# A change to a kernel

A Trainium2 kernel in Tile. Each change is traced through the code before it is run; then its result is given, and at the end why.

## The inputs

From the reference program:

~~~python
D_MODEL = 1024
BATCH = 1
SEQ = 2048
DEPTH = 1
CHUNK = 64
A_HEADS = 4
A_HEAD_DIM = 64
A_WIDTH = A_HEADS * A_HEAD_DIM
SGU_BLOCK = 128
B_WIDTH = 256
CONV_WIDTH = 31
C_HEADS = 8
C_HEAD_DIM = 64
C_WIDTH = C_HEADS * C_HEAD_DIM
DECAY_LORA = 64
ICLR_LORA = 64
MIX_WIDTH = A_WIDTH + B_WIDTH + C_WIDTH
PLE_DIM = 256
C_SHIFT_COLS = 3 * C_WIDTH + DECAY_LORA + ICLR_LORA
IN_COLS = 3 * A_WIDTH + 3 * B_WIDTH + C_SHIFT_COLS + C_WIDTH
RMS_EPS = 1e-6
LN_EPS = 1e-5
GN_EPS = 64e-5
DECAY_SCALE = math.exp(-0.5)
kernel_name = "hybrid_sgu_conformer_rwkv7_stream"
_drawn_inputs = setup_inputs
def setup_inputs(seed: int = 0) -> dict:
    key = jax.random.key(seed)
    ks = jax.random.split(key, 40)
    f32 = jnp.float32
    def nrm(k, shape, scale):
        return jax.random.normal(k, shape, f32) * scale
    def gain(k, shape):
        return 1.0 + 0.05 * jax.random.normal(k, shape, f32)
    L = DEPTH
    return {
        'x': nrm(ks[0], (BATCH, SEQ, D_MODEL), 1.0),
        'p': nrm(ks[1], (DEPTH, BATCH, SEQ, PLE_DIM), 1.0),
        'pre_norm_g': gain(ks[2], (L, D_MODEL)),
        'w_in': nrm(ks[3], (L, D_MODEL, IN_COLS), D_MODEL ** -0.5),
        'sgu_ln_g': gain(ks[4], (L, A_WIDTH)),
        'sgu_ln_b': nrm(ks[5], (L, A_WIDTH), 0.01),
        'sgu_w': nrm(ks[6], (L, A_HEADS, SGU_BLOCK, SGU_BLOCK), SGU_BLOCK ** -0.5),
        'sgu_b': 1.0 + nrm(ks[7], (L, A_HEADS, SGU_BLOCK), 0.1),
        'conv_w': nrm(ks[8], (L, CONV_WIDTH, B_WIDTH), CONV_WIDTH ** -0.5),
        'conv_b': nrm(ks[9], (L, B_WIDTH), 0.01),
        'conv_ln_g': gain(ks[10], (L, B_WIDTH)),
        'conv_ln_b': nrm(ks[11], (L, B_WIDTH), 0.01),
        'pw_w': nrm(ks[12], (L, B_WIDTH, B_WIDTH), B_WIDTH ** -0.5),
        'pw_b': nrm(ks[13], (L, B_WIDTH), 0.01),
        'shift_mu': jax.random.uniform(ks[14], (L, C_SHIFT_COLS), f32),
        'w0': nrm(ks[15], (L, C_WIDTH), 0.5),
        'w_up': nrm(ks[16], (L, DECAY_LORA, C_WIDTH), 0.5 * DECAY_LORA ** -0.5),
        'a0': nrm(ks[17], (L, C_WIDTH), 0.5),
        'a_up': nrm(ks[18], (L, ICLR_LORA, C_WIDTH), 0.5 * ICLR_LORA ** -0.5),
        'k_k': 0.85 + nrm(ks[19], (L, C_WIDTH), 0.05),
        'k_a': gain(ks[20], (L, C_WIDTH)),
        'r_k': nrm(ks[21], (L, C_HEADS, C_HEAD_DIM), 0.1),
        'lnx_g': gain(ks[22], (L, C_WIDTH)),
        'lnx_b': nrm(ks[23], (L, C_WIDTH), 0.01),
        'w_out': nrm(ks[24], (L, MIX_WIDTH, D_MODEL), MIX_WIDTH ** -0.5),
        'post_norm_g': gain(ks[25], (L, D_MODEL)),
        'ple_w': nrm(ks[26], (L, PLE_DIM, D_MODEL), PLE_DIM ** -0.5),
        'ple_gate_w': nrm(ks[27], (L, D_MODEL, D_MODEL), D_MODEL ** -0.5),
        'ple_gate_b': nrm(ks[28], (L, D_MODEL), 0.01),
    }
def setup_inputs(seed=0):
    import zlib
    import numpy as np
    out = dict(_drawn_inputs(seed))
    spreads = {}
    factors = {'sgu_ln_g': 4.287,
     'sgu_ln_b': 46.773,
     'conv_b': 8.0,
     'conv_ln_g': 4.609,
     'conv_ln_b': 59.558,
     'pw_b': 40.9,
     'k_k': 64.0,
     'lnx_b': 30.131,
     'ple_gate_b': 43.271,
     'sgu_b': 4.385,
     'w_up': 4.712,
     'k_a': 5.031,
     'lnx_g': 6.005}
    for name, (base, spread) in spreads.items():
        noise = np.random.default_rng([zlib.crc32(name.encode()), seed]).standard_normal(out[name].shape)
        drawn = base * np.exp(spread * noise) if base else spread * noise
        out[name] = __import__('jax').numpy.asarray(drawn.astype(out[name].dtype))
    for name, factor in factors.items():
        out[name] = (out[name] * factor).astype(out[name].dtype)
    return out
~~~

## The kernel

This version passes the check below. Parts that the changes do not touch are left out, as marked.

~~~python
import heapq
import math
from collections import defaultdict, deque
from contextlib import ExitStack
import concourse.bass as bass
import concourse.tile as tile
from concourse import mybir
from concourse.masks import make_identity
from concourse._compat import with_exitstack
F32 = mybir.dt.float32
F32R = mybir.dt.float32r
AF = mybir.ActivationFunctionType
ALU = mybir.AluOpType
AX = mybir.AxisListType
T = 2048
D = 1024
HT = 1024
DECAY = math.exp(-0.5)
RMS_EPS = 1e-6
LN_EPS = 1e-5
GN_EPS = 64e-5
V_PRE, V_MU, V_W0, V_A0, V_KK, V_KA, V_RK, V_LG, V_LB = 0, 8, 21, 25, 29, 33, 37, 41, 45
V_CB, V_CG, V_CBB, V_PB, V_SG, V_CW = 49, 51, 53, 55, 57, 59
V_N = 59 + 62
BUFS = {"L": 11, "mk": 7, "inv": 6, "w": 6, "jk": 1, "pg": 1, "ri": 1, "yc": 2, "yn": 1, "h": 2}
@with_exitstack
def hybrid_kernel(ctx, tc, x, x_t, w_in, vecs, wup, pw_w, sgu_wt, sgu_lnb, sgu_b,
                  w_out, post_g, p_t, ple_w, gate_w, gate_b, out):
    nc = tc.nc
    sb = ctx.enter_context(tc.tile_pool(name="sb", bufs=1))
    psp = ctx.enter_context(tc.tile_pool(name="ps", bufs=1, space=bass.MemoryType.PSUM))
    dr = ctx.enter_context(tc.tile_pool(name="dr", bufs=1, space=bass.MemoryType.DRAM))
    ab_s = dr.tile([4, 128, T], F32, name="ab_s")
    ar_s = dr.tile([32, 128, 4, 128], F32, name="ar_s")
    bk_s = dr.tile([32, 128, 4, 2, 64], F32, name="bk_s")
    v_s = dr.tile([T, 2, 4, 64], F32, name="v_s")
    bo_s = dr.tile([4, 128, T], F32, name="bo_s")
    sg_s = dr.tile([4, 128, T], F32, name="sg_s")
    mx_s = dr.tile([T, D], F32, name="mx_s")
    uid = [0]
    def nm(s):
        uid[0] += 1
        return f"{s}{uid[0]}"
    def new(tag, shape=(128, 1024), dt=F32):
        return sb.tile(list(shape), dt, tag=tag, bufs=BUFS[tag], name=nm(tag))
    def at(v):
        tc.cur_priority = int(v * 1000)
    def run(streams):
        heap = []
        for i, g in enumerate(streams):
            heapq.heappush(heap, (next(g), i, g))
        while heap:
            t, i, g = heapq.heappop(heap)
            at(t)
            try:
                heapq.heappush(heap, (next(g), i, g))
            except StopIteration:
                pass
    def zps():
        return psp.tile([128, 1024], F32, tag="z", bufs=2, name=nm("z"))
    def mps(shape=(128, 512), tag="m"):
        return psp.tile(list(shape), F32, tag=tag, bufs=2, name=nm(tag))
    epsr = sb.tile([128, 3], F32, name="epsr")
# ... lines 64 to 66 left out
    warm = sb.tile([128, 1], F32, name="warm")
    nc.scalar.activation(warm, epsr[:, 0:1], AF.Sqrt)
    ident = sb.tile([128, 128], F32, name="ident")
    make_identity(nc, ident)
    ones64 = sb.tile([128, 128], F32R, name="ones64")
    onesm = sb.tile([128, 128], F32R, name="onesm")
    mask = sb.tile([128, 128], F32, name="mask")
# ... lines 74 to 79 left out
    for lo in (0, 64):
# ... lines 81 to 89 left out
    unit = sb.tile([128, 60], F32, name="unit")
# ... lines 91 to 103 left out
    vc = sb.tile([128, V_N], F32, name="vc")
    nc.scalar.copy(vc, vps)
    om = sb.tile([128, 17], F32, name="om")
# ... lines 107 to 110 left out
    def col(i):
        return vc[:, i:i + 1]
# ... lines 113 to 142 left out
    zl = sb.tile([128, 13], F32, name="zl")
    halo = sb.tile([128, 2, 30], F32, name="halo")
    nc.gpsimd.memset(halo, 0.0)
    pc = sb.tile([128, 32, 4], F32, name="pc")
    def rstd(dst, src, scale, eps_col, n):
        nc.scalar.activation(dst, src, AF.Sqrt, scale=scale, bias=epsr[:, eps_col:eps_col + 1])
        nc.vector.reciprocal(dst, dst)
    def norm_h(g):
        xt = []
        if g == 0:
            for i in range(4):
# ... lines 154 to 158 left out
                rs = sb.tile([128, 2], F32, tag="rs1", bufs=2, name=nm("rs"))
# ... lines 160 to 165 left out
        ssq = sb.tile([128, 4], F32, tag="ssq", bufs=2, name=nm("ssq"))
# ... lines 167 to 170 left out
        rs = sb.tile([128, 4], F32, tag="rs", bufs=2, name=nm("rs"))
# ... lines 172 to 186 left out
    def parts(src, eng):
        hl = [new("mk", dt=F32R) for _ in range(2)]
        nc.scalar.copy(hl[0], src)
        eng.tensor_tensor(out=hl[1], in0=src, in1=hl[0], op=ALU.subtract)
        return hl
    def sums(ps, ones, hls, sl):
        n = 0
        for hl in hls:
            for t in hl:
                nc.tensor.matmul(ps, lhsT=ones, rhs=t[:, sl], start=(n == 0), stop=(n == 2 * len(hls) - 1))
                n += 1
    def recip(t):
        for g in range(4):
            nc.vector.reciprocal(t[:, g * 256:(g + 1) * 256], t[:, g * 256:(g + 1) * 256])
# ... lines 201 to 225 left out
    def load_w(*cts, tag="w"):
        wrs = [new(tag) for _ in cts]
        for wr, ct in zip(wrs, cts):
            nc.sync.dma_start(out=wr, in_=w_in[ct])
        r = []
        for wr in wrs:
            ws = [new("w", dt=F32R) for _ in range(2)]
            nc.scalar.copy(ws[0], wr)
            nc.gpsimd.tensor_tensor(out=ws[1], in0=wr, in1=ws[0], op=ALU.subtract)
            r.append(ws)
        return r if len(cts) > 1 else r[0]
    def gemm1(z, ws, h, g):
        n = 0
        for k in range(8):
            for a, b in ((0, 0), (0, 1), (1, 0)):
                nc.tensor.matmul(z[:, g * 512:(g + 1) * 512], lhsT=ws[a][:, k * 128:(k + 1) * 128],
                                 rhs=h[:, b, k, :], start=(n == 0), stop=(n == 23))
                n += 1
                yield 0.216
    def gemm(z, ws, h, g):
        for _ in gemm1(z, ws, h, g):
            pass
    def gemm_t(z, ws, h, first):
        def product(i, a, b, k, start, stop):
            nc.tensor.matmul(z[:, i * 256:(i + 1) * 256], lhsT=h[:, b, k, i * 128:(i + 1) * 128],
                             rhs=ws[k // 4][a][:, (k % 4) * 256:(k % 4 + 1) * 256], start=start, stop=stop)
        if first:
# ... lines 253 to 261 left out
    def shift(j, half, z, tag="L"):
        o = new(tag)
        nc.scalar.activation(o, z, AF.Identity, scale=om[:, j:j + 1])
        nc.vector.scalar_tensor_tensor(out=o[:, 1:], in0=z[:, :HT - 1], scalar=col(V_MU + j), in1=o[:, 1:],
                                       op0=ALU.mult, op1=ALU.add)
        if half == 1:
            nc.vector.scalar_tensor_tensor(out=o[:, 0:1], in0=zl[:, j:j + 1], scalar=col(V_MU + j),
                                           in1=o[:, 0:1], op0=ALU.mult, op1=ALU.add)
        else:
            nc.scalar.copy(zl[:, j:j + 1], z[:, HT - 1:HT])
        return o
    def ch(t):
        return t.rearrange("p (c s) -> p c s", s=64)
    ORDER = [2, 8, 3, 6, 24, 9, 7, 12, 16, 13, 20, 17, 21, 4, 14, 0, 18, 22, 15, 19, 5, 23, 1, 10, 11, 25, 26, 27, 28]
    NG = len(ORDER)
    NT = 6
    LORD = [2, 3] + [ct for ct in ORDER if ct not in (2, 3)]
    TG = {ct: i for i, ct in enumerate(ORDER)}
    W, Z, H, X = {}, {}, {}, {}
    XO = ((-1, -0.94, -0.92, -0.88, -0.86), (-0.84, -0.83, -0.82, -0.81, -0.8))
    def s_weights():
        for half in range(2):
            for n, ct in enumerate(LORD):
# ... lines 285 to 291 left out
                elif half == 0 or n < NG - NT + 2:
                    yield half * NG + n - 2.5
                    W[half, ct] = load_w(ct, tag="inv" if n == 2 else "w")
    def s_x():
        for half in range(2):
            b0 = half * (NG - 3.5)
            for g in range(2):
                ng = norm_h(2 * half + g)
                for t in XO[g]:
                    yield b0 + t
                    next(ng, None)
    def s_gemm():
        for half in range(2):
# ... lines 305 to 308 left out
            n = 0
            while n < (NG if half == 0 else NG - NT):
                two = half == 0 and n == NG - 2
                yield b0 + n
                cts = ORDER[n:n + 2] if two else ORDER[n:n + 1]
                for ct in cts:
                    Z[half, ct] = zps()
# ... lines 316 to 320 left out
                for g in range(2):
                    at(b0 + n + (g if two else 0))
                    for ct in cts:
                        gemm(Z[half, ct], W[half, ct], H[2 * half + g], g)
                n += len(cts)
    def s_lora(half, st):
# ... lines 327 to 329 left out
        at(b0 + TG[24] - 5)
        o = shift(12, half, zz, "mk")
        nc.scalar.activation(o[0:64, :], o[0:64, :], AF.Tanh)
        st["wa"] = []
        for j, tag in enumerate(("pg", "mk")):
            wa = new(tag, dt=F32R)
            hi, lo = slice(64 * j, 64 * j + 64), slice(64 - 64 * j, 128 - 64 * j)
            nc.scalar.copy(wa[hi], o[hi])
            nc.gpsimd.tensor_tensor(out=wa[lo], in0=o[hi], in1=wa[hi], op=ALU.subtract)
            st["wa"].append(wa)
    def s_conv(half, ct, st):
        b0 = half * NG
        yield b0 + TG[8 + ct] + 0.1
        at(b0 + TG[8 + ct] - 5)
        sg = new("mk")
        nc.scalar.activation(sg, Z[half, 8 + ct], AF.Sigmoid)
        yield b0 + TG[6 + ct] + 0.1
# ... lines 347 to 360 left out
    def s_prep(half, p, st):
# ... lines 362 to 365 left out
        sw = new("L", (128, 16, 65))
        ic = new("mk")
        nc.gpsimd.memset(sw[:, :, 0:1], 0.0)
        def lora(ps, j):
            sl, hi = slice(g * 512, (g + 1) * 512), slice(64 * j, 64 * j + 64)
            nc.tensor.matmul(ps, lhsT=wup_h[:, j, p * 128:(p + 1) * 128], rhs=wa[j][:, sl], start=True, stop=False)
            nc.tensor.matmul(ps, lhsT=wup_l[hi, p * 128:(p + 1) * 128], rhs=wa[j][hi, sl], start=False, stop=True)
        for g in range(2):
            lp = mps(tag="c")
            lora(lp, 0)
            nc.scalar.activation(sw[:, 8 * g:8 * g + 8, 1:65], lp.rearrange("p (c s) -> p c s", s=64),
                                 AF.Sigmoid, bias=col(V_W0 + p))
            lp = mps(tag="c")
            lora(lp, 1)
            nc.scalar.activation(ic[:, g * 512:(g + 1) * 512], lp, AF.Sigmoid, bias=col(V_A0 + p))
# ... lines 381 to 385 left out
        nc.scalar.activation(ep, ep, AF.Exp, scale=-DECAY)
        nc.scalar.copy(pc[:, 16 * half:16 * half + 16, p], ep[:, :, 64])
        yield b0 + TG[12 + p] + 0.1
        at(b0 + TG[12 + p] - 5)
# ... lines 390 to 393 left out
        yield b0 + TG[16 + p] + 0.0
        rn = new("mk")
        nc.scalar.activation(rn, ks_, AF.Square, scale=col(V_KK + p))
        hl = parts(rn, nc.gpsimd)
        for g in range(2):
            sp = mps()
            sums(sp, ones64, [hl], slice(g * 512, (g + 1) * 512))
            nc.vector.tensor_scalar(out=rn[:, g * 512:(g + 1) * 512], in0=sp, scalar1=1e-12, scalar2=None,
                                    op0=ALU.max)
        nc.scalar.activation(rn, rn, AF.Sqrt)
# ... lines 404 to 410 left out
        for g in range(2):
            ar = new("L", (128, 8, 128))
            c8 = slice(8 * g, 8 * g + 8)
            nc.vector.scalar_tensor_tensor(out=ar[:, :, 0:64], in0=ch(rn)[:, c8], scalar=-1.0,
                                           in1=ep[:, c8, 0:64], op0=ALU.mult, op1=ALU.mult)
            nc.vector.tensor_tensor(out=ar[:, :, 64:128], in0=ch(rs_)[:, c8], in1=ep[:, c8, 1:65], op=ALU.mult)
            c0 = 16 * half + 8 * g
            nc.sync.dma_start(out=ar_s[c0:c0 + 8, :, p, :].rearrange("c p s -> p c s"), in_=ar)
        nc.gpsimd.tensor_tensor(out=rn, in0=rn, in1=ic, op=ALU.mult)
        nc.scalar.activation(ic, ic, AF.Identity, scale=col(V_KA + p), bias=om[:, 13 + p:14 + p])
# ... lines 421 to 424 left out
        for par in range(2):
# ... lines 426 to 428 left out
            nc.sync.dma_start(out=dst[:, 1 - par], in_=ch(em)[lo:lo + 64])
        vt = new("mk")
        for g in range(2):
            tp = mps()
            for i in range(4):
                nc.tensor.transpose(tp[:, i * 128:(i + 1) * 128],
                                    vs_[:, g * 512 + i * 128:g * 512 + (i + 1) * 128], ident)
            nc.scalar.copy(vt[:, g * 512:(g + 1) * 512], tp)
        for par in range(2):
            nc.sync.dma_start(
# ... lines 439 to 444 left out
        for g in range(2):
            sp = mps()
            sl = slice(g * 512, (g + 1) * 512)
            sums(sp, ones64, [hl], sl)
            nc.vector.tensor_tensor(out=vs_[:, sl], in0=sp, in1=vs_[:, sl], op=ALU.mult)
        nc.sync.dma_start(out=bo_s[p, :, t0:t0 + HT], in_=vs_)
    def silu_c(half, p):
        sg = new("pg")
        nc.scalar.activation(sg, Z[half, 25 + p], AF.Silu)
        nc.sync.dma_start(out=sg_s[p, :, half * HT:half * HT + HT], in_=sg)
    def s_silu(half):
        for p in range(4):
            b = half * NG + TG[25 + p]
            yield b + 0.1
            at(b - 5)
            silu_c(half, p)
    def s_sgu(half, st):
        b0 = half * NG
        t0 = half * HT
        vn = [new("mk", (128, 4, 256)) for _ in range(2)]
        mv = sb.tile([128, 8, 2], F32, tag="mv", bufs=2, name=nm("mv"))
        for g in range(2):
# ... lines 467 to 469 left out
            rs2 = sb.tile([128, 4], F32, tag="rs2", bufs=2, name=nm("rs2"))
            for i in range(4):
                bst = sb.tile([128, 6], F32, tag="st", bufs=4, name=nm("st"))
# ... lines 473 to 478 left out
        for ct in range(2):
            yield b0 + TG[4 + ct] + 0.1
            at(b0 + TG[4 + ct] - 5)
            ga = new("mk")
            nc.scalar.activation(ga, Z[half, 4 + ct], AF.Silu)
            yield b0 + TG[ct] + 0.1
            at(b0 + TG[ct] - 5)
            nc.vector.tensor_tensor(out=ga, in0=Z[half, ct], in1=ga, op=ALU.mult)
            yield b0 + TG[ct] + 0.5
            oa = new("mk")
            for g in range(2):
                mp = mps((128, 4, 128))
                for b in range(4):
                    for e in range(2):
                        hd = 2 * ct + e
                        nc.tensor.matmul(mp[64 * e:64 * e + 64, b, :],
                                         lhsT=vn[g][:, b, hd * 64:hd * 64 + 64], rhs=swt[:, hd, :],
                                         start=True, stop=True)
                og = oa.rearrange("p (g b t) -> p g b t", g=2, t=128)[:, g]
                nc.vector.scalar_tensor_tensor(out=og, in0=mp, scalar=col(V_SG + ct),
# ... lines 499 to 502 left out
    def s_pw(half, st):
# ... lines 504 to 508 left out
        for g in range(2):
            sl = slice(g * 512, (g + 1) * 512)
            mp = mps()
            sums(mp, onesm, hls, sl)
            for ct in range(2):
# ... lines 514 to 516 left out
        for ct in range(2):
            sq = new("mk")
            nc.scalar.activation(sq, cv[ct], AF.Square)
            hls.append(parts(sq, nc.vector))
        rb = new("mk")
        for g in range(2):
            sl = slice(g * 512, (g + 1) * 512)
            vp = mps()
            sums(vp, onesm, hls, sl)
            nc.scalar.activation(rb[:, sl], vp, AF.Sqrt, bias=epsr[:, 1:2])
        yield b0 + NG - 7.0
        recip(rb)
        for ct in range(2):
            nc.vector.tensor_tensor(out=cv[ct], in0=cv[ct], in1=rb, op=ALU.mult)
            nc.scalar.activation(cv[ct], cv[ct], AF.Silu, scale=col(V_CG + ct), bias=col(V_CBB + ct))
        if half == 0:
            for ct in range(2):
                yield b0 + TG[10 + ct] + 0.1
                at(b0 + TG[10 + ct] - 5)
                pw_in(half, ct, st)
                for _ in pw_out(half, ct, st):
                    pass
    def pw_in(half, ct, st):
        st["gb", ct] = gb = new("pg")
        nc.scalar.activation(gb, Z[half, 10 + ct], AF.Silu)
    def pw_out(half, ct, st):
        gb = st["gb", ct]
        for g in range(2):
            sl = slice(g * 512, (g + 1) * 512)
            pp = mps(tag="c")
            for k in range(2):
                nc.tensor.matmul(pp, lhsT=pw_t[:, k, ct * 128:(ct + 1) * 128], rhs=st["cv", k][:, sl],
                                 start=(k == 0), stop=(k == 1))
                yield 0.86
            nc.vector.scalar_tensor_tensor(out=gb[:, sl], in0=pp, scalar=col(V_PB + ct), in1=gb[:, sl],
                                           op0=ALU.add, op1=ALU.mult)
        nc.sync.dma_start(out=ab_s[2 + ct, :, half * HT:half * HT + HT], in_=gb)
    S = []
    S += [s_weights(), s_x(), s_gemm(), s_silu(0), s_const()]
    for half in range(2):
        st = {}
        S += [s_lora(half, st), s_conv(half, 0, st), s_conv(half, 1, st)]
        S += [s_prep(half, p, st) for p in range(4)]
        S += [s_sgu(half, st), s_pw(half, st)]
    def split(dst_hi, dst_lo, src):
        nc.scalar.copy(dst_hi, src)
        nc.vector.tensor_tensor(out=dst_lo, in0=src, in1=dst_hi, op=ALU.subtract)
    run(S)
    P2 = 2 * NG - NT
    wo = []
    def load_wo(k):
        if k % 4 == 0:
            wo.append(new("h", (128, 2, 4, 1024), F32R))
        wr = new("w")
        nc.sync.dma_start(out=wr, in_=w_out[k * 128:(k + 1) * 128, :])
        nc.scalar.copy(wo[-1][:, 0, k % 4, :], wr)
        nc.vector.tensor_tensor(out=wo[-1][:, 1, k % 4, :], in0=wr, in1=wo[-1][:, 0, k % 4, :], op=ALU.subtract)
    def tail():
        cts = ORDER[NG - NT:]
        for n, ct in enumerate(cts[:-2]):
# ... lines 577 to 579 left out
            if ct < 12:
                pw_in(1, ct - 10, st)
                yield from pw_out(1, ct - 10, st)
            else:
                silu_c(1, ct - 25)
            if n + 2 < NT:
                W[1, cts[n + 2]] = load_w(cts[n + 2])
        for ct in cts[-2:]:
            Z[1, ct] = zps()
        for g in range(2):
            for ct in cts[-2:]:
                yield from gemm1(Z[1, ct], W[1, ct], H[2 + g], g)
                if g == 1:
                    silu_c(1, ct - 25)
            for k in range(4):
                load_wo(4 * g + k)
        pg.append(new("pg"))
        nc.sync.dma_start(out=pg[0], in_=post_g.partition_broadcast(128))
    fq = deque()
    now = [0]
    forced = defaultdict(list)
    def mix(gens, budget=0.0):
        f = now[0]
        used = owed = 0.0
        for g in gens:
            for c in g:
                used += c
                owed += MIX * c
                if owed > 0.4:
                    for c in pad(owed):
                        used += c
                        owed -= c
        for _ in pad(budget - used):
            pass
    def fill(budget):
        at(P2 + 0.4 * now[0])
        mix(forced.pop(now[0], []), budget)
        now[0] += 1
    def pad(t):
        f = now[0]
        while fq and t > 0 and fq[0][0] <= f:
            try:
                c = next(fq[0][1])
                t -= c
                yield c
            except StopIteration:
                fq.popleft()
    def wait(t):
        yield from pad(t)
    def hot():
        at(P2 + 0.4 * now[0] - 8)
    def load_chunk(u, s, i):
        if i == 0:
            u.update({"ar": [], "bt": [], "bk": [], "mk": []})
        c = 2 * s + i
        arbt = new("L", (128, 2, 4, 128))
# ... lines 636 to 639 left out
        nc.sync.dma_start(out=bk, in_=bk_s[c].rearrange("p q k s -> p q (k s)"))
        u["ar"].append(arbt[:, 0])
        u["bt"].append(arbt[:, 1])
        u["bk"].append(bk)
    def load_v(u, s):
        c = 2 * s
        uv2 = new("L", (128, 2, 2, 256))
        for par in range(2):
            lo = 64 * par
            if c == 0:
                nc.gpsimd.memset(uv2[lo:lo + 64, 0, par, :], 0.0)
            lo = 64 - lo
            for k in range(2):
                nc.sync.dma_start(out=uv2[lo:lo + 64, k, par, :],
                                  in_=v_s[(c + k) * 64:(c + k + 1) * 64, par].rearrange("t q d -> t (q d)"))
        u["uv"] = [uv2[:, 0], uv2[:, 1]]
    def scores(u, i, tag="m"):
        if i == 0:
            u["e"] = new("inv", (128, 4, 8, 32))
        gd = u["e"][:, 0]
        ar, bk, bt = u["ar"][i], u["bk"][i], u["bt"][i]
        mk = new("mk", (128, 2, 4, 128))
        u["mk"].append(mk)
        sp = [mps((128, 4, 128), t) for t in ("m", tag)]
        for par in range(2):
            lo = 64 * par
            for p in range(4):
                nc.tensor.matmul(sp[par][:, p, :], lhsT=bk[lo:lo + 64, p, :], rhs=ar[lo:lo + 64, p, :],
                                 start=True, stop=True)
                yield 0.27
        for par in range(2):
            nc.vector.tensor_tensor(out=mk[:, par], in0=sp[par],
                                    in1=mask.unsqueeze(1).to_broadcast([128, 4, 128]), op=ALU.mult)
        for q in range(4):
            par, s0 = q // 2, 32 * (q % 2)
            nc.scalar.copy(gd[32 * q:32 * q + 32, 4 * i:4 * i + 4, :], mk[32 * q:32 * q + 32, par, :, s0:s0 + 32])
        tp = mps((128, 4, 128))
        for p in range(4):
            nc.tensor.transpose(tp[:, p, :], bk[:, p, :], ident)
            yield 0.22
        nc.scalar.copy(bt, tp)
    def inverse(u, s):
        gd, tmp, td, tn = [u["e"][:, i] for i in range(4)]
        ml = new("inv", (128, 32, 32))
        nc.vector.transpose(out=ml.rearrange("l t s -> l (t s)"),
                            in_=gd.rearrange("p c t -> p t c").unsqueeze(2).to_broadcast([128, 32, 4, 8]))
        tl = gd
        nc.vector.tensor_copy(out=tl, in_=tinit)
        if s % 2 == 0:
            tts[0] = new("inv", (128, 2, 8, 64))
        u["tt"] = tt = tts[0][:, s % 2]
        for q in (1, 3):
            nc.gpsimd.memset(tt[32 * q:32 * q + 32, :, 0:32], 0.0)
        for i in range(2):
            for par in range(2):
                lo = 64 * par
                mk, ar = u["mk"][i], u["ar"][i]
                nc.gpsimd.tensor_copy(out=tt[lo:lo + 32, 4 * i:4 * i + 4, 32:64], in_=mk[lo:lo + 32, par, :, 32:64])
                nc.gpsimd.tensor_copy(out=mk[lo:lo + 64, par, :, 0:64], in_=ar[lo:lo + 64, :, 0:64])
        for m in range(31, 0, -1):
            j0 = m // 4
            nj = 8 - j0
            nc.vector.tensor_tensor(out=tmp[:, :nj, :m], in0=tl[:, j0:, m:m + 1].to_broadcast([128, nj, m]),
                                    in1=ml[:, m, :m].unsqueeze(1).to_broadcast([128, nj, m]), op=ALU.mult)
            nc.vector.tensor_tensor(out=tl[:, j0:, :m], in0=tl[:, j0:, :m], in1=tmp[:, :nj, :m], op=ALU.add)
        nc.vector.transpose(out=td.rearrange("p c (j d) -> p j d c", d=4), in_=tl.rearrange("l j s -> l (j s)"))
        nc.vector.transpose(out=tn.rearrange("p c t -> p (c t)"), in_=td.rearrange("p c t -> p (c t)"))
        for q in range(4):
            s0 = 32 * (q % 2)
            nc.scalar.copy(tt[32 * q:32 * q + 32, :, s0:s0 + 32], td[32 * q:32 * q + 32])
    def below1(u):
        tn = u["e"][:, 3]
        zp = mps((128, 8, 32))
        for cp in range(8):
            for par in range(2):
                lo = 64 * par
                nc.tensor.matmul(zp[lo + 32:lo + 64, cp, :], lhsT=u["tt"][lo:lo + 32, cp, 32:64],
                                 rhs=tn[lo:lo + 32, cp, :], start=True, stop=True, tile_position=(lo, lo + 32))
        zs = u["e"][:, 1]
        for par in range(2):
            lo = 64 * par + 32
            nc.scalar.copy(zs[lo:lo + 32], zp[lo:lo + 32])
        yield 0.6
    def below2(u):
        zs, td, tt = u["e"][:, 1], u["e"][:, 2], u["tt"]
        tp = mps((128, 8, 32))
        for cp in range(8):
            for par in range(2):
                lo = 64 * par
                nc.tensor.matmul(tp[lo:lo + 32, cp, :], lhsT=zs[lo + 32:lo + 64, cp, :],
                                 rhs=td[lo + 32:lo + 64, cp, :], start=True, stop=True, tile_position=(lo + 32, lo))
        for par in range(2):
            lo = 64 * par
            nc.scalar.copy(tt[lo:lo + 32, :, 32:64], tp[lo:lo + 32])
        yield 0.6
    def chain(s, u, i, state, yc):
        c = 2 * s + i
        ar, uv, mk, bt = u["ar"][i], u["uv"][i], u["mk"][i], u["bt"][i]
        hot()
        ru = mps((128, 2, 256), tag="c")
        rp, up = ru[:, 0], ru[:, 1]
        for p in range(4):
            for par in range(2):
                lo = 64 * par
                o = rp[lo:lo + 64, p * 64:(p + 1) * 64]
                nc.tensor.matmul(o, lhsT=mk[:, par, p, 0:64], rhs=uv[:, par, p * 64:(p + 1) * 64],
                                 start=True, stop=True)
        rc = ring[:, c % 2]
        nc.vector.tensor_copy(out=rc, in_=rp)
        fill(BUD + 0.0)
        hot()
        tt = u["tt"]
        for p in range(4):
            for par in range(2):
                lo = 64 * par
                nc.tensor.matmul(up[lo:lo + 64, p * 64:(p + 1) * 64], lhsT=tt[lo:lo + 64, 4 * i + p, :],
                                 rhs=rc[lo:lo + 64, p * 64:(p + 1) * 64], start=True, stop=True)
        nc.scalar.copy(uv[0:64, 0, :], up[0:64, :])
        nc.scalar.copy(uv[64:128, 1, :], up[64:128, :])
        fill(BUD + 0.125)
        hot()
        sy = mps((128, 2, 4, 64), tag="c")
        sp, yp = sy[:, 0], sy[:, 1]
        st2 = ring[:, 2 + (c + 1) % 2]
        if c < 31:
            for p in range(4):
                for par in range(2):
                    lo = 64 * par
                    nc.tensor.matmul(sp[lo:lo + 64, p, :], lhsT=bt[:, p, lo:lo + 64],
                                     rhs=uv[:, par, p * 64:(p + 1) * 64], start=True, stop=True)
            sv = st2.rearrange("p (q d) -> p q d", d=64)
            decay = pc[:, c, :].unsqueeze(2).to_broadcast([128, 4, 64])
            nc.vector.tensor_tensor(out=sv, in0=sp, in1=state.rearrange("p (q d) -> p q d", d=64), op=ALU.add)
            nuv = u["uv"][1] if i == 0 else U[s + 1]["uv"][0]
            for par in range(2):
                hi = slice(64 * par, 64 * par + 64)
                nc.vector.tensor_tensor(out=nuv[hi, par, :].rearrange("p (q d) -> p q d", d=64), in0=sv[hi],
                                        in1=decay[hi], op=ALU.mult)
            nc.gpsimd.tensor_tensor(out=sv, in0=sv, in1=decay, op=ALU.mult)
        fill(BUD + -1.0)
        hot()
        for p in range(4):
            for par in range(2):
                lo = 64 * par
                o = yp[lo:lo + 64, p, :]
                nc.tensor.matmul(o, lhsT=state[lo:lo + 64, p * 64:(p + 1) * 64], rhs=ar[lo:lo + 64, p, 64:128],
                                 start=True, stop=False)
                nc.tensor.matmul(o, lhsT=uv[:, par, p * 64:(p + 1) * 64], rhs=mk[:, par, p, 64:128],
                                 start=False, stop=True)
        nc.scalar.copy(yc[:, :, 64 * i:64 * i + 64], yp)
        return st2
    F = {}
    def norm1(t, yc):
        yn = new("yn", (128, 512))
        yk = mps(tag="c")
        for p in range(4):
            nc.tensor.transpose(yk[:, p * 128:(p + 1) * 128], yc[:, p, :], ident)
        yield 0.43
        yv = yk.rearrange("t (h d) -> t h d", d=64)
        gmv = sb.tile([128, 8, 2], F32, tag="mv", bufs=2, name=nm("gmv"))
        for h in range(8):
            st = sb.tile([128, 6], F32, tag="st", bufs=4, name=nm("st"))
            nc.vector.bn_stats(out=st, in_=yv[:, h, :])
            nc.vector.bn_aggr(out=gmv[:, h, :], in_=st)
        grs = sb.tile([128, 8], F32, tag="grs", bufs=2, name=nm("grs"))
        rstd(grs, gmv[:, :, 1], 1.0, 2, 8)
        yh = yn.rearrange("t (h d) -> t h d", d=64)
        nc.vector.tensor_tensor(out=yh, in0=yv, in1=gmv[:, :, 0:1].to_broadcast([128, 8, 64]), op=ALU.subtract)
        nc.gpsimd.tensor_tensor(out=yh, in0=yh, in1=grs.unsqueeze(2).to_broadcast([128, 8, 64]), op=ALU.mult)
        tsl = slice(t * 128, (t + 1) * 128)
        bs = new("w", (128, 2, 4, 128))
        nc.sync.dma_start(out=bs[:, 0], in_=bo_s[:, :, tsl].rearrange("q p t -> p q t"))
        nc.sync.dma_start(out=bs[:, 1], in_=sg_s[:, :, tsl].rearrange("q p t -> p q t"))
        oc = new("w", (128, 8, 128))
        nc.sync.dma_start(out=oc[:, 0:4, :], in_=ab_s[:, :, tsl].rearrange("q p t -> p q t"))
        F[t] = (yn, bs, oc)
    def norm2(t):
        yn, bs, oc = F[t]
        yt = mps((128, 4, 128))
        for p in range(4):
            nc.tensor.transpose(yt[:, p, :], yn[:, p * 128:(p + 1) * 128], ident)
        yield 0.43
        for p in range(4):
# ... lines 823 to 826 left out
        oT = [new("w", (128, 8, 128), F32R) for _ in range(2)]
        nc.scalar.copy(oT[0], oc)
        nc.gpsimd.tensor_tensor(out=oT[1], in0=oc, in1=oT[0], op=ALU.subtract)
        F[t] = oT
    def outgemm(t):
# ... lines 832 to 834 left out
        for k in range(8):
            for nh in range(2):
                for n, (a, b) in enumerate(((0, 0), (0, 1), (1, 0))):
                    nc.tensor.matmul(mx[:, nh * 512:(nh + 1) * 512], lhsT=oT[a][:, k, :],
                                     rhs=wo[k // 4][:, b, k % 4, nh * 512:(nh + 1) * 512],
                                     start=(k == 0 and n == 0), stop=(k == 7 and n == 2))
                    yield 0.216
        jk = new("jk")
        sq = sb.tile([128, 1], F32, tag="sq1", bufs=2, name=nm("sq"))
# ... lines 844 to 848 left out
    def load_gate(k):
# ... lines 850 to 856 left out
        if 4 <= k < 8:
            hl = [gw["h"][:, j, k - 4, :] for j in range(2)]
        else:
            hl = [new("mk" if k == 8 or k == 9 and j == 0 else "L", dt=F32R) for j in range(2)]
        wr = new("w")
        src = gate_w[k * 128:(k + 1) * 128, :] if k < 8 else ple_w[(k - 8) * 128:(k - 7) * 128, :]
        nc.sync.dma_start(out=wr, in_=src)
        split(hl[0], hl[1], wr)
        gw[k] = hl
    G = {}
    def gate_in(i):
# ... lines 868 to 874 left out
        nc.sync.dma_start(out=pt, in_=p_t.rearrange("(k p) t -> p k t", p=128)[:, :, tsl])
        pT = new("yc", (128, 2, 2, 128), F32R)
        split(pT[:, 0], pT[:, 1], pt)
        xT = [new("w", (128, 8, 128), F32R) for _ in range(2)]
        G[i] = (x2, pT, xT)
    def gate_tr(i):
        x2, pT, xT = G[i]
        for b in range(2):
            tp = mps((128, 4, 128))
            for k in range(4):
                nc.tensor.transpose(tp[:, k, :], x2[:, (4 * b + k) * 128:(4 * b + k + 1) * 128], ident)
            nc.scalar.copy(xT[0][:, 4 * b:4 * b + 4, :], tp)
            nc.vector.tensor_tensor(out=xT[1][:, 4 * b:4 * b + 4, :], in0=tp,
                                    in1=xT[0][:, 4 * b:4 * b + 4, :], op=ALU.subtract)
    def gate_mm(i):
# ... lines 890 to 893 left out
        ot = new("inv")
        blocks = (range(4), range(4, 8)) if i == 0 else (range(8),)
        pps = []
        def pp_mm(nh):
            pp = mps(tag="c")
            pps.append(pp)
            n = 0
            for k in range(2):
                for a, b in ((0, 0), (0, 1), (1, 0)):
                    nc.tensor.matmul(pp, lhsT=pT[:, a, k, :], rhs=gw[8 + k][b][:, nh * 512:(nh + 1) * 512],
                                     start=(n == 0), stop=(n == 5))
                    n += 1
                    yield 0.216
        def tail_out(sl, z, pp):
            nc.vector.tensor_tensor(out=ot[:, sl], in0=z, in1=gbb[:, sl], op=ALU.add)
            nc.scalar.activation(ot[:, sl], ot[:, sl], AF.Sigmoid)
            nc.vector.tensor_tensor(out=ot[:, sl], in0=pp, in1=ot[:, sl], op=ALU.mult)
            nc.vector.tensor_tensor(out=ot[:, sl], in0=ot[:, sl], in1=x2[:, sl], op=ALU.add)
        for ks in blocks:
            last = ks[-1] == 7
            for nh in range(2):
                if ks[0] == 0:
                    yield from pp_mm(nh)
                w = 256 if i == 15 and nh == 1 else 512
                for c0 in range(512 * nh, 512 * nh + 512, w):
                    sl = slice(c0, c0 + w)
                    z = mps()[:, 0:w] if c0 == 768 else gz[:, sl]
                    for k in ks:
                        for n, (a, b) in enumerate(((0, 0), (0, 1), (1, 0))):
                            nc.tensor.matmul(z, lhsT=xT[a][:, k, :], rhs=gw[k][b][:, sl],
                                             start=(k == 0 and n == 0), stop=(k == 7 and n == 2))
                            yield 0.216
                    if last:
                        tail_out(sl, z, pps[nh][:, c0 % 512:c0 % 512 + w])
                        if i == 15:
                            nc.sync.dma_start(out=out[tsl, sl], in_=ot[:, sl])
            if not last:
                yield None
        if i < 15:
            nc.sync.dma_start(out=out[tsl, :], in_=ot)
    NS = 16
    BUD = 2.1
    MIX = 0.7
    U = [{} for _ in range(NS + 1)]
    tts = [None]
    def call(fn, *a):
        def g():
            fn(*a)
            return
            yield
        return g()
    pg = []
    with tc.manual_schedule(engines={mybir.EngineType.PE}):
        at(P2)
        ring = new("ri", (128, 4, 256))
        state = ring[:, 2]
        nc.gpsimd.memset(state, 0.0)
        for s in range(3):
            for i in range(2):
                load_chunk(U[s], s, i)
            if s == 0:
                load_v(U[0], 0)
        tl = tail()
        fq.append((0, tl))
        def go(t, *gens):
            at(P2)
            mix(gens, t)
        go(9.75)
        for s in range(2):
            for i in range(2):
                go(0.85, scores(U[s], i, "c"))
            inverse(U[s], s)
        go(23.0)
        go(1.7, below1(U[0]))
        go(1.1, below2(U[0]))
        for s in range(NS):
            f = now[0]
            at(P2 + 0.4 * f)
            if s + 1 < NS:
                un = U[s + 1]
                forced[f + 2].append(call(load_v, un, s + 1))
                forced[f + 5].append(below1(un))
                forced[f + 5].append(wait(0.7))
                forced[f + 6].append(below2(un))
            if s + 2 < NS:
                un = U[s + 2]
                forced[f + 1].append(scores(un, 0))
                forced[f + 2].append(scores(un, 1))
                forced[f + 2].append(call(inverse, un, s + 2))
            if s + 3 < NS:
# ... lines 984 to 986 left out
            if s == NS - 2:
# ... lines 988 to 990 left out
                forced[f + 12].append(call(gate_tr, 0))
            yc = new("yc", (128, 4, 128))
            for i in range(2):
                state = chain(s, U[s], i, state, yc)
            f = now[0]
            forced[f + 0].append(norm1(s, yc))
            forced[f + 2].append(norm2(s))
            fq.append((f + (3 if s >= NS - 3 else 5), outgemm(s)))
            U[s].clear()
        P3 = P2 + 0.4 * now[0]
        gates = [gate_mm(0)]
        def upto(g):
            for c in g:
                if c is None:
                    return
        fill(BUD)
        while fq and fq[0][0] <= now[0] + 3:
            fill(BUD)
        now[0] += 1
        fill(0)
        upto(gates[0])
        now[0] += 4
        while fq:
            fill(BUD)
        for k in range(4, 8):
            load_gate(k)
        for i in range(16):
            at(P3 + 1.4 * i)
            g = gates[0] if i == 0 else gate_mm(i)
            for n, _ in enumerate(g):
                if n == 2 and i < 15:
                    gate_in(i + 1)
                if n == (18 if i == 0 else 36) and i < 15:
                    gate_tr(i + 1)
_TC = dict(schedule_with_timeline_sim=True)
_NAMES = ["x", "x_t", "w_in", "vecs", "wup", "pw_w", "sgu_wt", "sgu_lnb", "sgu_b",
# ... lines 1027 to 1029 left out
    def c(a):
        return np.ascontiguousarray(a)
    def rows(a):
        return np.reshape(a, (-1, 128))
# ... lines 1034 to 1055 left out
def kernel(**inputs):
# ... lines 1057 to 1059 left out
    laid = _layout({k: _np.asarray(v) for k, v in inputs.items()})
    nc = _bacc.Bacc("TRN2", target_bir_lowering=False, num_devices=1)
    arrays, args = {}, []
    for name in _NAMES:
        a = laid[name]
        arrays[f"in_{name}_dram"] = a
        args.append(nc.dram_tensor(f"in_{name}_dram", a.shape, mybir.dt.from_np(a.dtype), kind="ExternalInput").ap())
    args.append(nc.dram_tensor("out_0_dram", (T, D), F32, kind="ExternalOutput").ap())
# ... lines 1068 to 1072 left out
~~~

## The check

Each version is built for the chip and then run in the instruction-level simulator with its race detector on. The run must end, and the outputs must be finite and agree with the reference within bounds. A version can fail by a data race, a semaphore race, a deadlock, NaN or inf, wrong values, a read of memory that it has not written, or a refusal by the build. The simulator fills memory that was never written with NaN and refuses most reads of bytes that still belong to an earlier tile. Tile gives a tile its slot at its first write; tiles of one tag take their slots in the order in which the code first writes them, while other ready work may be reordered; a deadlock over slots is found when the kernel is built.

## Change 1, to the kernel above

~~~diff
--- before.py
+++ after.py
@@ -543,11 +543,11 @@
         gb = st["gb", ct]
         for g in range(2):
             sl = slice(g * 512, (g + 1) * 512)
-            pp = mps(tag="c")
+            pp = mps(tag="c" if half == 0 else "m")
             for k in range(2):
                 nc.tensor.matmul(pp, lhsT=pw_t[:, k, ct * 128:(ct + 1) * 128], rhs=st["cv", k][:, sl],
                                  start=(k == 0), stop=(k == 1))
-                yield 0.86
+            yield 1.72
             nc.vector.scalar_tensor_tensor(out=gb[:, sl], in0=pp, scalar=col(V_PB + ct), in1=gb[:, sl],
                                            op0=ALU.add, op1=ALU.mult)
         nc.sync.dma_start(out=ab_s[2 + ct, :, half * HT:half * HT + HT], in_=gb)
@@ -661,12 +661,12 @@
         mk = new("mk", (128, 2, 4, 128))
         u["mk"].append(mk)
         sp = [mps((128, 4, 128), t) for t in ("m", tag)]
-        for par in range(2):
-            lo = 64 * par
-            for p in range(4):
+        for p in range(4):
+            for par in range(2):
+                lo = 64 * par
                 nc.tensor.matmul(sp[par][:, p, :], lhsT=bk[lo:lo + 64, p, :], rhs=ar[lo:lo + 64, p, :],
                                  start=True, stop=True)
-                yield 0.27
+        yield 1.35
         for par in range(2):
             nc.vector.tensor_tensor(out=mk[:, par], in0=sp[par],
                                     in1=mask.unsqueeze(1).to_broadcast([128, 4, 128]), op=ALU.mult)
@@ -676,7 +676,7 @@
         tp = mps((128, 4, 128))
         for p in range(4):
             nc.tensor.transpose(tp[:, p, :], bk[:, p, :], ident)
-            yield 0.22
+        yield 0.45
         nc.scalar.copy(bt, tp)
     def inverse(u, s):
         gd, tmp, td, tn = [u["e"][:, i] for i in range(4)]
@@ -736,30 +736,35 @@
         c = 2 * s + i
         ar, uv, mk, bt = u["ar"][i], u["uv"][i], u["mk"][i], u["bt"][i]
         hot()
-        ru = mps((128, 2, 256), tag="c")
-        rp, up = ru[:, 0], ru[:, 1]
+        rs = mps((128, 2, 4, 64), tag="c")
+        rp, sp = rs[:, 0], rs[:, 1]
         for p in range(4):
             for par in range(2):
                 lo = 64 * par
-                o = rp[lo:lo + 64, p * 64:(p + 1) * 64]
-                nc.tensor.matmul(o, lhsT=mk[:, par, p, 0:64], rhs=uv[:, par, p * 64:(p + 1) * 64],
+                nc.tensor.matmul(rp[lo:lo + 64, p, :], lhsT=mk[:, par, p, 0:64], rhs=uv[:, par, p * 64:(p + 1) * 64],
                                  start=True, stop=True)
         rc = ring[:, c % 2]
-        nc.vector.tensor_copy(out=rc, in_=rp)
-        fill(BUD + 0.0)
+        nc.vector.tensor_copy(out=rc, in_=rp.rearrange("p q d -> p (q d)"))
+        fill(BUD)
         hot()
+        uy = mps((128, 2, 4, 64), tag="c")
+        up, yp = uy[:, 0], uy[:, 1]
         tt = u["tt"]
         for p in range(4):
             for par in range(2):
                 lo = 64 * par
-                nc.tensor.matmul(up[lo:lo + 64, p * 64:(p + 1) * 64], lhsT=tt[lo:lo + 64, 4 * i + p, :],
+                nc.tensor.matmul(up[lo:lo + 64, p, :], lhsT=tt[lo:lo + 64, 4 * i + p, :],
                                  rhs=rc[lo:lo + 64, p * 64:(p + 1) * 64], start=True, stop=True)
-        nc.scalar.copy(uv[0:64, 0, :], up[0:64, :])
-        nc.scalar.copy(uv[64:128, 1, :], up[64:128, :])
+        for p in range(4):
+            for par in range(2):
+                lo = 64 * par
+                nc.tensor.matmul(yp[lo:lo + 64, p, :], lhsT=state[lo:lo + 64, p * 64:(p + 1) * 64],
+                                 rhs=ar[lo:lo + 64, p, 64:128], start=(p == 0), stop=False,
+                                 skip_group_check=True)
+        nc.scalar.copy(uv[0:64, 0, :], up[0:64].rearrange("p q d -> p (q d)"))
+        nc.scalar.copy(uv[64:128, 1, :], up[64:128].rearrange("p q d -> p (q d)"))
         fill(BUD + 0.125)
         hot()
-        sy = mps((128, 2, 4, 64), tag="c")
-        sp, yp = sy[:, 0], sy[:, 1]
         st2 = ring[:, 2 + (c + 1) % 2]
         if c < 31:
             for p in range(4):
@@ -767,6 +772,12 @@
                     lo = 64 * par
                     nc.tensor.matmul(sp[lo:lo + 64, p, :], lhsT=bt[:, p, lo:lo + 64],
                                      rhs=uv[:, par, p * 64:(p + 1) * 64], start=True, stop=True)
+        for p in range(4):
+            for par in range(2):
+                lo = 64 * par
+                nc.tensor.matmul(yp[lo:lo + 64, p, :], lhsT=uv[:, par, p * 64:(p + 1) * 64],
+                                 rhs=mk[:, par, p, 64:128], start=False, stop=True, skip_group_check=True)
+        if c < 31:
             sv = st2.rearrange("p (q d) -> p q d", d=64)
             decay = pc[:, c, :].unsqueeze(2).to_broadcast([128, 4, 64])
             nc.vector.tensor_tensor(out=sv, in0=sp, in1=state.rearrange("p (q d) -> p q d", d=64), op=ALU.add)
@@ -776,22 +787,13 @@
                 nc.vector.tensor_tensor(out=nuv[hi, par, :].rearrange("p (q d) -> p q d", d=64), in0=sv[hi],
                                         in1=decay[hi], op=ALU.mult)
             nc.gpsimd.tensor_tensor(out=sv, in0=sv, in1=decay, op=ALU.mult)
+        nc.scalar.copy(yc[:, :, 64 * i:64 * i + 64], yp)
         fill(BUD + -1.0)
-        hot()
-        for p in range(4):
-            for par in range(2):
-                lo = 64 * par
-                o = yp[lo:lo + 64, p, :]
-                nc.tensor.matmul(o, lhsT=state[lo:lo + 64, p * 64:(p + 1) * 64], rhs=ar[lo:lo + 64, p, 64:128],
-                                 start=True, stop=False)
-                nc.tensor.matmul(o, lhsT=uv[:, par, p * 64:(p + 1) * 64], rhs=mk[:, par, p, 64:128],
-                                 start=False, stop=True)
-        nc.scalar.copy(yc[:, :, 64 * i:64 * i + 64], yp)
         return st2
     F = {}
     def norm1(t, yc):
         yn = new("yn", (128, 512))
-        yk = mps(tag="c")
+        yk = mps()
         for p in range(4):
             nc.tensor.transpose(yk[:, p * 128:(p + 1) * 128], yc[:, p, :], ident)
         yield 0.43
~~~

### Trace

1. Hunks in order.
- `pw_out`: `pp` moves to tag "m" for half 1; two 0.86 yields become one of 1.72 after both matmuls.
- `scores`: matmuls alternate `par`; yields become 1.35 and 0.45 in place of 8 x 0.27 and 4 x 0.22.
- `chain`: "c" tiles become `rs` (rp, sp) and `uy` (up, yp). The state half of yp moves beside up, with `start=(p == 0)`; the uv half and the `yc` copy move before the third fill.
- `norm1`: `yk` moves from "c" to "m".

2. Does `uy` keep its partial sum? It is 2 x 4 x 64 x 4 = 2048 bytes, one bank. The up matmuls start first, each clearing the bank's bits on its two quadrants. Then yp p=0 clears quadrants 0-1 (par 0) and 2-3 (par 1). p=1..3 find clear bits and overwrite. The uv matmuls find set bits and add. The Trainium skill's page on PSUM describes this idiom for groups with disjoint columns. Between the halves the only `start=True` writes of chain are sp, in the other bank. Closed.

3. rs bank: rp is read into `rc` before sp's matmuls, which need uv, hence up, hence rc. Clearing bits there harms no accumulation. At c=31 sp is neither written nor read. Closed.

4. Row tiles in `scores`: par 0 uses rows 0-63 into sp[0], par 1 rows 64-127 into sp[1], two different tiles and so two banks. No shared bank. In chain, par 0 and par 1 write different quadrants. Closed.

5. Tag "c" has 2 slots, and in the second fill both are held until later PE work. Printed fillers there include scores in the loop (both "m") and tail's `pw_out(1, ..)` ("m"); norm1 and norm2 ("m") come in the first and third fills. No "c" write is seen. `gate_mm` comes after the loop. Closed for printed lines.

6. Tag "m": can a yield leave a half-written tile? scores, below1/2, norm1, norm2 and pw_out all finish their PE writes before the yield, and their readers are not on PE. So an "m" slot frees unless that reader itself waits for something behind PE's fixed order. This depends on how far `tail` has advanced, and the new yields change that pace. Count it.

7. Tail's matmuls: cts = 10, 11, 25, 26, then 27 and 28 interleaved by g. Left-out lines 577 to 579 are taken as the Z tile and two `gemm1` calls (48 yields), as the surrounding loop implies. W27's last use is small yield 192 + 24 + 24 + 24 = 264; its `ws[0]` is last used at 263. W28 is loaded after 192.

8. Prologue, n = small yields. go(9.75): 46. First scores: owed 0.945 gives 2 small and one 1.72, n=48. Second: the other 1.72. Third and fourth: 5 each, n=58. go(23): 38 small, 3.44 of pw, then 11.352/0.216 gives 53, n=149. below1: 2+4, n=155. below2: 2+1, n=158.

9. s=0. f0: 10, 168. f1: 5, 173. f2: 5, 178. f3: 10, 188. f4: 11, 199. f5: below1 2, `wait(0.7)` 4 plus 3 owed, 208.
s=1. f6: below2 2, norm1(0), then pad(0.638) 3, 213. f7: 5, 218. f8: norm2(0) leaves owed 0.301, scores raises it to 1.246, 6, 224. f9: 10, 234. f10: 11, 245. f11: 7, 252.
s=2. f12: 5, 257. f13: 5, 262. f14: norm2(1) comes first (appended at the end of s=1); owed 0.301 is below 0.4, so no pad. Then scores(U[4], 1).
So 262 tail matmuls precede that scores in PE order; 263 and 264 come after it. Under the old yields each scores gave about 9 tail yields against 5, which puts the tail near its end by f14.

10. Does anything before that scores need W27's slots? "w" has 6. After W28 is loaded: W27 x2, W28 x2. norm1(0) takes bs0 and oc0: full. norm2(0) writes `oT[0]` into bs0's freed slot. `oT[1]` is computed by `in0=oc, in1=oT[0]`, so oc0 is still live while it is written. Live: W27 x2, W28 x2, oc0, oT[0] = 6. oT[1] must wait for a W27 release, that is, matmul 263.

11. Later "w" tiles follow in order: load_wo's `wr` (after n=240), then bs1 and oc1 from norm1(1) at f12. None can be written before oT[1]. Does PE then need bs1 or oc1? norm2(1) writes yt1 in "m". Its readers are in left-out lines 823 to 826; the printed remainder only unpacks `yn, bs, oc`, transposes yn into yt, and then copies all of oc, whose blocks 4 to 7 norm1 never fills. So those lines must carry yt with bs into oc. They need oc1 at least.

12. Next "m" tiles are sp[0] and sp[1] of scores(U[4], 1). sp[0] takes the slot of the earlier tp; sp[1] needs yt1's, since sp[0] is only partly written (matmuls now alternate). yt1 waits on oc1, oc1 on oT[1], oT[1] on W27, W27 on matmul 263, and PE order is fixed by `manual_schedule` with 263 behind sp[1]. This is a cycle.

13. Check on the same event one block earlier: yt0 at f8 reads bs0 and oc0, both already placed, and oT of block 0 is needed only by outgemm, behind tail in `fq`. No stall there. Left-out lines 984 to 986 could add yields only if they are not plain loads; load_chunk's left-out tags are not guessed at. The margin is two matmuls, so an unseen filler could close it.

14. Weighing: the accumulation in `uy` is sound, and bank use and "c" slots close. The fault met first is the slot cycle through "w" and "m", from the tail advancing too slowly under the shorter scores yields. It depends on trace order, not on timing, so it would be found as the kernel is built. The forecast is a deadlock, with some doubt from left-out lines and the narrow count.

Verdict before the run: it deadlocks (chance of passing: 27 in 100).

### Result

The version deadlocked.

~~~text
DeadlockException: Deadlock detected!
Tile m1283_11272 (needed by I-11273, InstMatmult from kernel.py::798) is waiting for a slot of tag 'm' of pool 'ps' (bufs=2); all of that tag's slots are held by m1280_11257, m1281_11264.
Tile w1277_11185 (needed by I-11187, InstTensorTensor from kernel.py::831) is waiting for a slot of tag 'w' of pool 'sb' (bufs=6); all of that tag's slots are held by w1190_10512, w1191_10513, w1226_10882, w1227_10883, w1261_11091, w1276_11184.
If the tiles on a line above must be live at the same time, raise bufs= for their tag or give some of them another tag.
  line 1070, in kernel: with tile.TileContext(nc, **_TC) as tc:
~~~

## Trying a fix

The waiting 'm' tile m1283 belongs to a transpose at 798, norm1's yk. Its holders m1280 and m1281, seven numbers apart and directly before it, fit gate_tr(0)'s two tp, so this is norm1(15), not step 12's scores. The tp readers write xT in "w", behind w1277, norm2(14)'s oT[1]. Holders w1190/w1191 and w1226/w1227 are likely oT of blocks 12 and 13, w1261 oc, w1276 oT[0]. Outgemm(12)'s remaining matmuls stand behind yk on PE. By the trace's counting an s with scores advances fq by about 44 yields, while outgemm needs 48: the 1.35 and 0.45 replaced 2.16 and 0.88. The repair tried here restores the filler rate; moving yk alone leaves norm2(15)'s yt behind the same tp.

~~~diff
--- before.py
+++ after.py
@@ -667,5 +667,5 @@
                 nc.tensor.matmul(sp[par][:, p, :], lhsT=bk[lo:lo + 64, p, :], rhs=ar[lo:lo + 64, p, :],
                                  start=True, stop=True)
-        yield 1.35
+        yield 2.16
         for par in range(2):
             nc.vector.tensor_tensor(out=mk[:, par], in0=sp[par],
@@ -677,5 +677,5 @@
         for p in range(4):
             nc.tensor.transpose(tp[:, p, :], bk[:, p, :], ident)
-        yield 0.45
+        yield 0.88
         nc.scalar.copy(bt, tp)
     def inverse(u, s):
~~~

Each scores now owes about 2.13, or ten small yields, so an s gives near 55 against 48. The backlog closes around block 8, and outgemm(12) stands before gate_tr(0) on PE, leaving "w" room for oT and xT. The early W27 cycle also gains: about 300 tail matmuls precede f14's scores instead of 262. Alternating matmuls, banks and the rs/uy split stay. The risk is left-out "w" tiles near the gate, or a value fault the deadlock hid. Chance of passing: 77 in 100.

The patched version passed the check.

The pass bears out the filler-rate repair, not the forecast's room or counts, and the patched version was not run on a chip. It cures the backlog for the check and gives up the shorter charges of scores. `yk` still shares "m". "By the trace's counting": recounted, 46, not 44. "about 300 tail matmuls": tail has 288. "moving yk alone leaves" is unproven: 18 fillers precede that `yt`, outgemm(12) lacks 9.

## Why change 1 failed

PE is under `manual_schedule`, so an outgemm runs only where `pad` places it, and the fillers placed must get through the tail and then 48 per block soon enough. Otherwise the backlog holds "w" slots that readers of later "m" tiles need. The rule comes from the message and the code. If the left-out lines add no filler, 903 small yields precede `norm1(15)`: 288 of the tail and 615 of the outgemms, which is twelve whole blocks and 39 of the 48 of outgemm(12). Before the change, `yk` was on "c" and each scores yielded 3.04, about nine fillers. The patch restores the 3.04 alone and passes, so the move of `yk` is safe at that rate.

On a chip. The build stops while the instructions are being ordered, so no program exists and nothing reaches a chip.

The trace in hindsight. The outcome was reached by a wrong cause: the right kind of loop, at the wrong block. Step 9 is false at "f11: 7, 252": below1 gives 2, `wait(0.7)` 4 plus 3 owed, so 9 and 254, as at f5. Then f12 ends at 259 and f13 at 264, so matmul 263 precedes scores(U[4], 1). "So 262 tail matmuls precede that scores" is therefore false (264), and so is step 12's "with 263 behind sp[1]". Step 12's "This is a cycle" and step 13's "The margin is two matmuls" fall with it. Step 14's "from the tail advancing too slowly" names the wrong work: the slots are held for outgemms, which lag behind the tail and then gain 46 fillers per block against 48. Step 6 leaves `gate_tr(0)`, a printed forced call, out of its list of "m" users. Step 2's accumulation was untested by the failing build; the patched version, which keeps it, passed. Steps 7, 11 and 13 rested on left-out lines. Step 6's question about readers waiting behind PE's order was the useful one.

To carry over. When a change coarsens the yields of a hand-ordered PE filler queue or moves a tile to another tag, count filler per block against the queued work through the last block, and see which slots the backlog still holds when later PE writes need theirs.
